# A change to a kernel

A Trainium2 kernel in Tile. Each change is traced through the code before it is run; then its result is given, and at the end why.

## The inputs

From the reference program:

~~~python
D_MODEL = 2048
BATCH = 1
SEQ = 256
DEPTH = 1
MEM_LEN = 256
HEAD_DIM = 128
MOBA_HEADS = 8
MOBA_BLOCK = 256
MOBA_TOPK = 3
MOBA_Q_CHUNK = 16
DIL_CONFIGS = ((128, 1), (512, 4), (2048, 16))
DIL_HEADS_PER_GROUP = 4
MEM_HEADS = 4
MEM_HEAD_DIM = 256
ROPE_THETA = 10000.0
RMS_EPS = 1e-6
NEG = -1e30
N_BRANCH = 3
W_A = MOBA_HEADS * HEAD_DIM
W_B_QKV = len(DIL_CONFIGS) * DIL_HEADS_PER_GROUP * HEAD_DIM
W_B_OUT = DIL_HEADS_PER_GROUP * HEAD_DIM
W_M = MEM_HEADS * MEM_HEAD_DIM
IN_SPLITS = (W_A, W_A, W_A, W_A, W_B_QKV, W_B_QKV, W_B_QKV, W_B_OUT, W_M, W_M, N_BRANCH * D_MODEL)
IN_WIDTH = sum(IN_SPLITS)
D_MIX = D_MODEL
D_LRU = D_MIX // 2
D_RET = D_MIX - D_LRU
LRU_BLOCKS = 8
LRU_BLOCK_W = D_LRU // LRU_BLOCKS
CONV_W = 4
LRU_C = 8.0
RET_HEADS = 8
RET_HD = D_RET // RET_HEADS
CHUNK = 128
ROPE_BASE = 10000.0
D_FF = ((8 * D_MODEL + 3 * 256 - 1) // (3 * 256)) * 256
EPS = 1e-6
D_IN = 2 * D_LRU + 4 * D_RET
_drawn_inputs = setup_inputs
def setup_inputs(seed=0):
    out = dict(first_inputs(seed))
    for name, value in second_inputs(seed + 1).items():
        if name != "x":
            out[name + "_2"] = value
    return out
def setup_inputs(seed=0):
    import zlib
    import numpy as np
    out = dict(_drawn_inputs(seed))
    spreads = {}
    factors = {'norm_in_g': 4.155,
     'norm_mem_g': 8.0,
     'ln1_w_2': 2.993,
     'conv_b_2': 9.186,
     'gate_a_b_2': 64.0,
     'gate_x_b_2': 64.0,
     'ret_gn_w_2': 6.805,
     'ln2_w_2': 3.998,
     'final_norm_w_2': 7.622}
    for name, (base, spread) in spreads.items():
        noise = np.random.default_rng([zlib.crc32(name.encode()), seed]).standard_normal(out[name].shape)
        drawn = base * np.exp(spread * noise) if base else spread * noise
        out[name] = __import__('jax').numpy.asarray(drawn.astype(out[name].dtype))
    for name, factor in factors.items():
        out[name] = (out[name] * factor).astype(out[name].dtype)
    return out
~~~

## The kernel

This version passes the check below.

~~~python
from collections import deque
from contextlib import ExitStack
import numpy as np
import concourse.bass as bass
import concourse.tile as tile
from concourse import mybir
from concourse._compat import with_exitstack
F32 = mybir.dt.float32
F32R = mybir.dt.float32r
AF = mybir.ActivationFunctionType
ALU = mybir.AluOpType
AX = mybir.AxisListType
P = 128
S = 256
D = 2048
NT = 2
KD = D // P
NCH = 4
EPS = 1e-6
DFF = 5632
NSLOT = 26
RBUFS = 4
TBUFS = 2
PATTERN = "SDSD"
PC = {}
_o = 0
for _n, _w in (("gmem", 16), ("gin", 16), ("gfin", 16), ("ln1", 16), ("ln2", 16), ("convw", 32),
               ("convb", 8), ("ba", 8), ("bx", 8), ("lam", 8), ("gn", 8)):
    PC[_n] = (_o, _w)
    _o += _w
NPAR = _o
CC = {}
_o = 0
for _n, _w in (("ident", 128), ("mask", 768), ("cos", 128), ("sin", 128)):
    CC[_n] = (_o, _w)
    _o += _w
NCONST = _o
@with_exitstack
def two_blocks(ctx: ExitStack, tc: tile.TileContext, x, xT, mem, memT, w_in, w_mem_kv, w_proj_a,
               w_proj_b, w_proj_m, w_out, w_in2, gaw, gxw, w_out2, w_gate, w_up, w_down,
               params, gfin_row, wfin_row, consts, decay, out):
    nc = tc.nc
    cp = ctx.enter_context(tc.tile_pool(name="cp", bufs=1))
    wp = ctx.enter_context(tc.tile_pool(name="wp", bufs=4))
    sp = ctx.enter_context(tc.tile_pool(name="sp", bufs=NSLOT))
    tp = ctx.enter_context(tc.tile_pool(name="tp", bufs=2))
    pp = ctx.enter_context(tc.tile_pool(name="pp", bufs=8, space=bass.MemoryType.PSUM))
    V = nc.vector
    A = nc.scalar
    def slot(shape, name, dt=F32):
        return sp.tile(shape, dt, tag="s4", name=name)
    def w512(name, shape=(P, 512)):
        return tp.tile(list(shape), F32, tag="w512", name=name, bufs=5)
    def small(shape, name, bufs=2):
        return tp.tile(shape, F32, tag=name, name=name, bufs=bufs)
    def f32(ap):
        return ap.bitcast(F32)
    def bank(name, shape=(P, 512)):
        return pp.tile(list(shape), F32, tag="ps", name=name)
    urgent = deque()
    queue = deque()
    done = set()
    def later(key, *pieces, q=queue):
        for i, p in enumerate(pieces):
            q.append((key if i == len(pieces) - 1 else None, p))
    def soon(key, *pieces):
        later(key, *pieces, q=urgent)
    def pause():
        pass
    def issue():
        key, piece = (urgent or queue).popleft()
        piece()
        if key is not None:
            done.add(key)
    def need(key):
        while key not in done:
            issue()
    par = cp.tile([P, NPAR], F32, name="par")
    nc.sync.dma_start(par, params)
    cst = cp.tile([P, NCONST], F32, name="cst")
    ident = cst[:, 0:P]
    mask = cst[:, CC["mask"][0]:CC["mask"][0] + 768].rearrange("p (a b) -> p a b", a=2)
    causal = mask[:, 1, 0:P]
    cosT = cst[:, CC["cos"][0]:CC["cos"][0] + 128].rearrange("p (t d) -> p t d", t=2)
    sinT = cst[:, CC["sin"][0]:CC["sin"][0] + 128].rearrange("p (t d) -> p t d", t=2)
    mhalf = cp.tile([P, 8], F32, name="mhalf")
    V.memset(mhalf, -0.5)
    def pc(name, i=0, n=1):
        o = PC[name][0] + i
        return par[:, o:o + n]
    class Lhs:
        def __init__(self):
            self.chunks = []
        def add(self, name):
            hi = slot([P, 4, S], name + "h", F32R)
            lo = slot([P, 4, S], name + "l", F32R)
            key = f"{name}#{len(done)}#{len(queue)}#{len(urgent)}#{len(self.chunks)}"
            self.chunks.append((hi, lo, key))
            return self.chunks[-1]
        def __call__(self, kt):
            hi, lo, key = self.chunks[kt // 4]
            need(key)
            return hi[:, kt % 4], lo[:, kt % 4]
    def gemm(name, w, r0, nk, col0, lhs, fine=False, tail=False, rate=1):
        ps = [bank(name) for _ in range(NT)]
        n_tail = 8 if tail else 0
        held = []
        def products(kt, t, hi, lo):
            xh, xl = lhs(kt)
            c = slice(t * P, (t + 1) * P)
            nc.tensor.matmul(ps[t], xh[:, c], hi, start=(kt == 0), stop=False)
            nc.tensor.matmul(ps[t], xh[:, c], lo, start=False, stop=False)
            nc.tensor.matmul(ps[t], xl[:, c], hi, start=False, stop=(kt == nk - 1))
        for g in range(0, nk, 4):
            n4 = min(4, nk - g)
            raw = wp.tile([P, 4, 512], F32, tag="raw", name="raw", bufs=RBUFS)
            cuts = (0, 1, 2, 4) if fine and g == 0 else (0, n4)
            if fine and g:
                lhs(g)
            for a, b in zip(cuts, cuts[1:]):
                if fine and g == 0:
                    lhs.fetch(0, a, b)
                nc.sync.dma_start(
                    raw[:, a:b],
                    w[r0 + (g + a) * P:r0 + (g + b) * P, col0:col0 + 512].rearrange("(k p) n -> p k n", p=P))
            for h in range(0, n4, 2):
                hi = wp.tile([P, 2, 512], F32R, tag="hi", name="hi")
                lo = wp.tile([P, 2, 512], F32R, tag="lo", name="lo")
                cuts = (0, 1, 2) if fine and g + h == 0 else (0, 2)
                for a, b in zip(cuts, cuts[1:]):
                    A.activation(hi[:, a:b], raw[:, h + a:h + b], AF.Copy)
                    V.tensor_tensor(out=lo[:, a:b], in0=raw[:, h + a:h + b], in1=f32(hi[:, a:b]), op=ALU.subtract)
                for k in range(2):
                    kt = g + h + k
                    if kt >= nk - n_tail:
                        held.append((kt, hi[:, k], lo[:, k]))
                        continue
                    for t in range(NT):
                        products(kt, t, hi[:, k], lo[:, k])
                for _ in range(rate):
                    if urgent or queue:
                        issue()
        for t in range(NT):
            for kt, hi, lo in held:
                products(kt, t, hi, lo)
        return ps
    FORM = {"1": 0, "2": 1, "4": 2, "5": 3, "6": 4, "3": 5, "7": 6}
    class Forms:
        def __init__(self):
            self.chunks = []
        def add(self, kind, name):
            if kind == "S":
                tiles = [[slot([P, 8, P], f"{name}{x}", F32R) for x in "hl"] for _ in range(2)]
            else:
                tiles = [slot([P, 4, S], f"{name}{x}", F32R) for x in "hl"]
                tiles.append(slot([P, 2, 4, P], f"{name}d", F32R))
            key = f"{name}#{len(done)}#{len(queue)}#{len(urgent)}#{len(self.chunks)}"
            self.chunks.append((kind, tiles, key))
            return self.chunks[-1]
        def __call__(self, q):
            need(self.chunks[q][2])
            return self.chunks[q]
    def a_tile(name, n):
        return tp.tile([P, n, P], F32, tag="pt", name=name)
    def next_forms(lhs, kind, name, src, gains):
        _, tiles, key = lhs.add(kind, name)
        def block(t, k):
            return src[:, t, k * P:(k + 1) * P]
        def piece(h):
            k1, k2 = 2 * h, 2 * h + 1
            a = a_tile("fa", 8)
            order = (((1, k1), (0, k1), (0, k2), (1, k2)) if kind == "S" else
                     ((0, k1), (1, k1), (0, k2), (1, k2)))
            ty = transposed("trm", [block(t, k) for t, k in order])
            for i, k in ((0, k1), (1, k2)):
                A.activation(flat(a[:, 2 * i:2 * i + 2]), ty[:, i * S:(i + 1) * S], AF.Copy, scale=gains[:, k:k + 1])
            if kind == "S":
                for o, i0, i1 in ((4, 0, 3), (5, 1, 4), (6, 2, 5), (7, 0, 1)):
                    V.tensor_tensor(out=a[:, o], in0=a[:, i0], in1=a[:, i1], op=ALU.subtract)
                split(tiles[h][0][:, 0:7], tiles[h][1][:, 0:7], a[:, 1:8])
            else:
                V.tensor_tensor(out=a[:, 4:6], in0=a[:, 0:4:2], in1=a[:, 1:4:2], op=ALU.subtract)
                split(flat(tiles[0][:, k1:k1 + 2]), flat(tiles[1][:, k1:k1 + 2]), flat(a[:, 0:4]))
                split(tiles[2][:, 0, k1:k1 + 2], tiles[2][:, 1, k1:k1 + 2], a[:, 4:6])
        soon(key, lambda: piece(0), lambda: piece(1))
    def gemm2(name, wa, ca, wb, cb, lhs, c11, c21):
        kinds = [c[0] for c in lhs.chunks]
        assert kinds[0] == "S" and kinds[-1] == "D"
        left = {b: 2 * kinds.count("S") + (4 * kinds.count("D") if b in "2345" else 0) for b in "1234567"}
        ps = {}
        def product(b, xh, xl, hi, lo):
            first = b not in ps
            if first:
                ps[b] = bank(name + b)
            left[b] -= 1
            nc.tensor.matmul(ps[b], xh, hi, start=first, stop=False)
            nc.tensor.matmul(ps[b], xh, lo, start=False, stop=False)
            nc.tensor.matmul(ps[b], xl, hi, start=False, stop=(left[b] == 0))
        def two_parts(src):
            hi = wp.tile([P, 2, 512], F32R, tag="hi", name="hi")
            lo = wp.tile([P, 2, 512], F32R, tag="lo", name="lo")
            split(hi, lo, src)
            return hi, lo
        def side():
            if urgent or queue:
                issue()
        def seven(tiles, ra, rb):
            def form(b, src):
                hi, lo = two_parts(src)
                for h in range(2):
                    product(b, tiles[h][0][:, FORM[b]], tiles[h][1][:, FORM[b]], hi[:, h], lo[:, h])
            b11, b21, b12, b22 = ra[:, 0::2], ra[:, 1::2], rb[:, 0::2], rb[:, 1::2]
            t1 = tp.tile([P, 2, 512], F32, tag="prob", name="t1", bufs=TBUFS)
            form("1", b11)
            V.tensor_tensor(out=t1, in0=b11, in1=b12, op=ALU.add)
            form("2", b21)
            form("5", t1)
            side()
            t3 = plus("t3", b12, b22, True)
            form("3", b22)
            t2 = plus("t2", t1, b22, True)
            side()
            form("7", t3)
            side()
            form("6", t2)
            t4 = plus("t4", t2, b21, True)
            form("4", t4)
            side()
        def direct(tiles, ra, rb, last):
            xh, xl, xd = tiles
            for raw, banks in ((ra, "24"), (rb, "53")):
                parts = []
                for h in range(2):
                    parts.append(two_parts(raw[:, 2 * h:2 * h + 2]))
                    side()
                def x(b, k, part):
                    if b == "3":
                        return xd[:, part, k]
                    t = 0 if b == "2" else 1
                    return (xh, xl)[part][:, k, t * P:(t + 1) * P]
                steps = [(b, k) for b in banks for k in range(4)] if last else [(b, k) for k in range(4) for b in banks]
                for b, k in steps:
                    hi, lo = parts[k // 2]
                    product(b, x(b, k, 0), x(b, k, 1), hi[:, k % 2], lo[:, k % 2])
        p1 = v = w = None
        for q, kind in enumerate(kinds):
            ra, rb = [wp.tile([P, 4, 512], F32, tag="raw", name="raw", bufs=RBUFS) for _ in range(2)]
            for raw, wt, c in ((ra, wa, ca), (rb, wb, cb)):
                nc.sync.dma_start(raw, wt[q * 512:(q + 1) * 512, c:c + 512].rearrange("(k p) n -> p k n", p=P))
            tiles = lhs(q)[1]
            if kind == "S":
                seven(tiles, ra, rb)
            else:
                direct(tiles, ra, rb, q == len(kinds) - 1)
            if left["1"] == 0 and p1 is None:
                p1, v, w = w512("p1"), w512("vv"), w512("ww")
                A.activation(p1, ps["1"], AF.Copy)
                V.tensor_tensor(out=v, in0=ps["6"], in1=p1, op=ALU.subtract)
                V.tensor_tensor(out=w, in0=ps["7"], in1=v, op=ALU.add)
        V.tensor_tensor(out=c11, in0=ps["2"], in1=p1, op=ALU.add)
        V.tensor_tensor(out=c21, in0=ps["4"], in1=w, op=ALU.subtract)
        V.tensor_tensor(out=v, in0=ps["5"], in1=v, op=ALU.add)
        V.tensor_tensor(out=w, in0=ps["5"], in1=w, op=ALU.add)
        V.tensor_tensor(out=v, in0=ps["3"], in1=v, op=ALU.add)
        return v, w
    def plus(name, a, b, inplace):
        if inplace:
            nc.gpsimd.dma_start(a, b, accum_op=ALU.add)
            return a
        t = tp.tile([P, 2, 512], F32, tag="prob", name=name, bufs=TBUFS)
        V.tensor_tensor(out=t, in0=a, in1=b, op=ALU.add)
        return t
    def square_sum(src, acc):
        junk = w512("junk")
        A.activation(junk, src, AF.Square, accum_out=acc)
    def rstd_from(ss, name, r=None):
        n = ss.shape[1]
        v = small([P, n], name + "v", 1)
        V.reduce_sum(v, ss, axis=AX.X)
        V.tensor_scalar(out=v, in0=v, scalar1=1.0 / D, scalar2=EPS, op0=ALU.mult, op1=ALU.add)
        if r is None:
            r = cp.tile([P, n], F32, name=name)
        nc.gpsimd.tensor_tensor(out=r, in0=v, in1=mhalf[:, 0:n], op=ALU.pow)
        return r
    def half_of(r, name):
        h = cp.tile([P, NT], F32, name=name)
        V.tensor_scalar(out=h, in0=r, scalar1=0.5, scalar2=None, op0=ALU.mult)
        return h
    def split(hi, lo, src, gain=None):
        if gain is None:
            A.activation(hi, src, AF.Copy)
            V.tensor_tensor(out=lo, in0=src, in1=f32(hi), op=ALU.subtract)
        else:
            A.activation(hi, src, AF.Copy, scale=gain)
            V.scalar_tensor_tensor(out=lo, in0=src, scalar=gain, in1=f32(hi), op0=ALU.mult, op1=ALU.subtract)
    def flat(ap):
        return ap.rearrange("p k s -> p (k s)")
    def transposed(name, blocks):
        ps = bank(name)
        for i, b in enumerate(blocks):
            nc.tensor.transpose(ps[:, i * P:(i + 1) * P], b, ident)
        return ps
    def next_lhs(lhs, name, src, gains=None, gain=None):
        hi, lo, key = lhs.add(name)
        def piece(k2):
            ty = transposed("trm", [src[:, t, (2 * k2 + k) * P:(2 * k2 + k + 1) * P]
                                    for k in range(2) for t in range(NT)])
            d = slice(2 * k2, 2 * k2 + 2)
            if gains is None:
                split(flat(hi[:, d]), flat(lo[:, d]), ty, gain)
            else:
                for k in range(2):
                    n = 2 * k2 + k
                    split(hi[:, n], lo[:, n], ty[:, k * S:(k + 1) * S], gains[:, n:n + 1])
        soon(key, lambda: piece(0), lambda: piece(1))
    def load_T(src, gname, nm, apart=False):
        lhs = Lhs()
        raws = {}
        def fetch(c, a=0, b=4):
            if c not in raws:
                raws[c] = slot([P, 4, S], nm + "raw")
            nc.sync.dma_start(raws[c][:, a:b],
                              src[c * 512 + a * P:c * 512 + b * P].rearrange("(k p) s -> p k s", p=P))
        lhs.fetch = fetch
        for c in range(NCH):
            hi, lo, key = lhs.add(f"{nm}{c}")
            def piece(c=c, hi=hi, lo=lo):
                if c or not apart:
                    fetch(c)
                for k in range(4):
                    split(hi[:, k], lo[:, k], raws[c][:, k], pc(gname, 4 * c + k))
            later(key, piece)
        return lhs
    def token_stats(src, nm, key, r, hr):
        ss = small([P, NT, NCH], nm + "ss", 1)
        def piece(c):
            t_ = slot([P, NT, 512], nm + "tok")
            nc.sync.dma_start(t_, src.rearrange("(t p) d -> p t d", p=P)[:, :, c * 512:(c + 1) * 512])
            for t in range(NT):
                square_sum(t_[:, t], ss[:, t, c:c + 1])
        def last():
            rstd_from(ss, nm + "r", r)
            if hr is not None:
                V.tensor_scalar(out=hr, in0=r, scalar1=0.5, scalar2=None, op0=ALU.mult)
        later(key, *[lambda c=c: piece(c) for c in range(NCH)], last)
    def evac_T(ps, r, dst):
        for t in range(NT):
            tmp = w512("ev")
            A.activation(tmp, ps[t], AF.Copy, scale=r[:, t:t + 1])
            def piece(t=t, tmp=tmp):
                tr = transposed("trq", [tmp[:, i * P:(i + 1) * P] for i in range(4)])
                A.activation(dst[:, :, t * P:(t + 1) * P], tr.rearrange("p (k c) -> p k c", k=4), AF.Copy)
            soon(None, piece)
    def evac_v(ps, r, name):
        dst = slot([P, NT, 512], name)
        for t in range(NT):
            A.activation(dst[:, t], ps[t], AF.Copy, scale=r[:, t:t + 1])
        return dst
    def evac_silu(ps, hr, name):
        dst = slot([P, NT, 512], name)
        for t in range(NT):
            th = w512("th")
            A.activation(th, ps[t], AF.Tanh, scale=hr[:, t:t + 1])
            V.scalar_tensor_tensor(out=dst[:, t], in0=th, scalar=1.0, in1=ps[t], op0=ALU.add, op1=ALU.mult)
        return dst
    def rope_tables(r, nm):
        cs = cp.tile([P, NT, 64], F32, name=nm + "c", tag="ropec")
        sn = cp.tile([P, NT, 64], F32, name=nm + "s", tag="ropes")
        for t in range(NT):
            V.tensor_scalar(out=cs[:, t], in0=cosT[:, t], scalar1=r[:, t:t + 1], scalar2=None, op0=ALU.mult)
            V.tensor_scalar(out=sn[:, t], in0=sinT[:, t], scalar1=r[:, t:t + 1], scalar2=None, op0=ALU.mult)
        return cs, sn
    def evac_rope(ps, tables, name):
        cs, sn = tables
        dst = slot([P, 4, S], name)
        for t in range(NT):
            src = ps[t].rearrange("p (h e d) -> p h e d", h=4, e=2)
            a = w512("ra", (P, 4, 2, 64))
            b = w512("rb", (P, 4, 2, 64))
            ct = cs[:, t].unsqueeze(1).unsqueeze(1).to_broadcast([P, 4, 2, 64])
            st = sn[:, t].unsqueeze(1).to_broadcast([P, 4, 64])
            V.tensor_tensor(out=a, in0=src, in1=ct, op=ALU.mult)
            V.tensor_tensor(out=b[:, :, 0], in0=src[:, :, 1], in1=st, op=ALU.mult)
            V.tensor_tensor(out=b[:, :, 1], in0=src[:, :, 0], in1=st, op=ALU.mult)
            V.tensor_tensor(out=a[:, :, 0], in0=a[:, :, 0], in1=b[:, :, 0], op=ALU.subtract)
            V.tensor_tensor(out=a[:, :, 1], in0=a[:, :, 1], in1=b[:, :, 1], op=ALU.add)
            def piece(t=t, a=a):
                tr = transposed("trq", [a[:, i].rearrange("p e d -> p (e d)") for i in range(4)])
                A.activation(dst[:, :, t * P:(t + 1) * P], tr.rearrange("p (k c) -> p k c", k=4), AF.Copy)
            soon(None, piece)
        return dst
    def prob_tile(name):
        return tp.tile([P, 768], F32, tag="prob", name=name, bufs=TBUFS)
    def pt_tile(name):
        return tp.tile([P, 768], F32, tag="pt", name=name)
    def inverse(l, hr, shape, name):
        rl = small(shape, name)
        V.reciprocal(rl, l)
        if len(shape) == 2:
            V.tensor_tensor(out=rl, in0=rl, in1=hr, op=ALU.mult)
        else:
            V.tensor_tensor(out=rl, in0=rl, in1=hr.unsqueeze(1).to_broadcast(shape), op=ALU.mult)
        return rl
    r_mem = cp.tile([P, NT], F32, name="r_mem")
    r_x = cp.tile([P, NT], F32, name="r_x")
    hr_x = cp.tile([P, NT], F32, name="hr_x")
    lm = load_T(memT, "gmem", "mn", apart=True)
    later(None, lambda: nc.sync.dma_start(cst, consts))
    mkT, mv, qmT, zm = [], [], [], []
    pm = [gemm("mk", w_mem_kv, 0, KD, 0, lm, fine=True)]
    token_stats(mem, "mem", "r_mem", r_mem, None)
    pm.append(gemm("mk", w_mem_kv, 0, KD, 512, lm))
    need("r_mem")
    for c in range(2):
        mkT.append(slot([P, 4, S], "mkT"))
        evac_T(pm[c], r_mem, mkT[c])
    lx = load_T(xT, "gin", "hn")
    token_stats(x, "x", "r_x", r_x, hr_x)
    for c in range(2):
        mv.append(evac_v(gemm("mv", w_mem_kv, 0, KD, 1024 + c * 512, lm), r_mem, "mv"))
    for c in range(2):
        ps = gemm("qm", w_in, 0, KD, 9216 + c * 512, lx)
        need("r_x")
        qmT.append(slot([P, 4, S], "qmT"))
        evac_T(ps, r_x, qmT[c])
    for c in range(2):
        zm.append(evac_silu(gemm("zm", w_in, 0, KD, 10240 + c * 512, lx), hr_x, "zm"))
    tabs = rope_tables(r_x, "rx")
    def mem_attention(lhs, c):
        scale = 256.0 ** -0.5
        hi, lo, key = lhs.add(f"ym{c}")
        st = {}
        def scores():
            sc = [bank("scm", (P, NT, S)) for _ in range(2)]
            for i in range(2):
                for t in range(NT):
                    for k in range(2):
                        nc.tensor.matmul(sc[i][:, t], qmT[c][:, 2 * i + k, t * P:(t + 1) * P],
                                         mkT[c][:, 2 * i + k], start=(k == 0), stop=(k == 1))
            mx = small([P, 2, NT], "mx")
            for i in range(2):
                V.reduce_max(mx[:, i], sc[i], axis=AX.X)
            nb = small([P, 2, NT], "nb")
            V.tensor_scalar(out=nb, in0=mx, scalar1=-scale, scalar2=None, op0=ALU.mult)
            l = small([P, 2, NT], "l")
            pr = tp.tile([P, 2, NT, S], F32, tag="prob", name="probm", bufs=TBUFS)
            for i in range(2):
                for t in range(NT):
                    A.activation(pr[:, i, t], sc[i][:, t], AF.Exp, scale=scale, bias=nb[:, i, t:t + 1],
                                 accum_out=l[:, i, t:t + 1])
            st["pr"] = pr
            st["rl"] = inverse(l, hr_x, [P, 2, NT], "rl")
        def turn(i):
            pr = st["pr"]
            tr = transposed("trp", [pr[:, i, t, m * P:(m + 1) * P] for m in range(2) for t in range(NT)])
            pt = pt_tile("ptm")
            A.activation(pt[:, 0:512], tr, AF.Copy)
            st["pt"] = pt
        def values(i):
            pt, rl = st["pt"], st["rl"]
            o = bank("om", (P, NT, S))
            for t in range(NT):
                for m in range(2):
                    nc.tensor.matmul(o[:, t], pt[:, m * S + t * P:m * S + (t + 1) * P],
                                     mv[c][:, m, i * S:(i + 1) * S], start=(m == 0), stop=(m == 1))
            y = w512("ym", (P, NT, S))
            for t in range(NT):
                V.scalar_tensor_tensor(out=y[:, t], in0=o[:, t], scalar=rl[:, i, t:t + 1],
                                       in1=zm[c][:, t, i * S:(i + 1) * S], op0=ALU.mult, op1=ALU.mult)
            st["y"] = y
        def finish(i):
            y = st["y"]
            ty = transposed("trm", [y[:, t, k * P:(k + 1) * P] for k in range(2) for t in range(NT)])
            d = slice(2 * i, 2 * i + 2)
            split(flat(hi[:, d]), flat(lo[:, d]), ty)
        later(None, scores)
        for i in range(2):
            later(key if i else None, lambda i=i: turn(i), lambda i=i: values(i), lambda i=i: finish(i))
    ym = Lhs()
    for c in range(2):
        mem_attention(ym, c)
    qa, ka, va, za = [], [], [], []
    for c in range(2):
        qa.append(evac_rope(gemm("qa", w_in, 0, KD, c * 512, lx), tabs, "qaT"))
        ka.append(evac_rope(gemm("ka", w_in, 0, KD, 1024 + c * 512, lx), tabs, "kaT"))
        va.append(evac_v(gemm("va", w_in, 0, KD, 2048 + c * 512, lx), r_x, "va"))
    for c in range(2):
        za.append(evac_silu(gemm("za", w_in, 0, KD, 3072 + c * 512, lx), hr_x, "za"))
    def causal_attention(hi, lo, c, hp, key):
        scale = 128.0 ** -0.5
        st = {}
        def scores():
            sc = [bank("sca") for _ in range(2)]
            for i in range(2):
                h = 2 * hp + i
                nc.tensor.matmul(sc[i][:, 0:P], qa[c][:, h, 0:P], ka[c][:, h, 0:P], start=True, stop=True)
                nc.tensor.matmul(sc[i][:, P:3 * P], qa[c][:, h, P:S], ka[c][:, h, :], start=True, stop=True)
            for i in range(2):
                for b in (0, 2):
                    blk = sc[i][:, b * P:(b + 1) * P]
                    V.tensor_tensor(out=blk, in0=blk, in1=causal, op=ALU.add)
            mx = small([P, 2, NT], "mx")
            for i in range(2):
                V.reduce_max(mx[:, i, 0:1], sc[i][:, 0:P], axis=AX.X)
                V.reduce_max(mx[:, i, 1:2], sc[i][:, P:3 * P], axis=AX.X)
            nb = small([P, 2, NT], "nb")
            V.tensor_scalar(out=nb, in0=mx, scalar1=-scale, scalar2=None, op0=ALU.mult)
            l = small([P, 2, NT], "l")
            pr = prob_tile("proba")
            for i in range(2):
                for t, (b, e) in enumerate(((0, P), (P, 3 * P))):
                    A.activation(pr[:, i * 384 + b:i * 384 + e], sc[i][:, b:e], AF.Exp, scale=scale,
                                 bias=nb[:, i, t:t + 1], accum_out=l[:, i, t:t + 1])
            st["pr"] = pr
            st["rl"] = inverse(l, hr_x, [P, 2, NT], "rl")
            st["pt"] = pt_tile("pta")
        def turn(i):
            pr, pt = st["pr"], st["pt"]
            tr = transposed("trp", [pr[:, i * 384 + b * P:i * 384 + (b + 1) * P] for b in range(3)])
            A.activation(pt[:, i * 384:(i + 1) * 384], tr[:, 0:384], AF.Copy)
        def values():
            pt, rl = st["pt"], st["rl"]
            o = bank("oa", (P, 2, NT, P))
            for i in range(2):
                hc = slice((2 * hp + i) * P, (2 * hp + i + 1) * P)
                pb = pt[:, i * 384:(i + 1) * 384]
                nc.tensor.matmul(o[:, i, 0], pb[:, 0:P], va[c][:, 0, hc], start=True, stop=True)
                nc.tensor.matmul(o[:, i, 1], pb[:, P:2 * P], va[c][:, 0, hc], start=True, stop=False)
                nc.tensor.matmul(o[:, i, 1], pb[:, 2 * P:3 * P], va[c][:, 1, hc], start=False, stop=True)
            y = w512("ya", (P, 2, NT, P))
            for i in range(2):
                h = 2 * hp + i
                for t in range(NT):
                    V.scalar_tensor_tensor(out=y[:, i, t], in0=o[:, i, t], scalar=rl[:, i, t:t + 1],
                                           in1=za[c][:, t, h * P:(h + 1) * P], op0=ALU.mult, op1=ALU.mult)
            st["y"] = y
        def finish():
            y = st["y"]
            ty = transposed("trm", [y[:, i, t] for i in range(2) for t in range(NT)])
            d = slice(2 * hp, 2 * hp + 2)
            split(flat(hi[:, d]), flat(lo[:, d]), ty)
        later(key, scores, lambda: turn(0), lambda: turn(1), values, finish)
    ya = Lhs()
    for c in range(2):
        hi, lo, key = ya.add(f"ya{c}")
        for hp in range(2):
            causal_attention(hi, lo, c, hp, key if hp else None)
    merged = [slot([P, NT, 512], f"mg{c}") for c in range(NCH)]
    def branch(gcol, w_proj, nk, lhs, first):
        for c in range(NCH):
            pg = gemm("gate", w_in, 0, KD, 11264 + gcol * D + c * 512, lx)
            th = tp.tile([P, NT, 512], F32, tag="thg", name="thg", bufs=1)
            for t in range(NT):
                A.activation(th[:, t], pg[t], AF.Tanh, scale=hr_x[:, t:t + 1])
            pp = gemm("proj", w_proj, 0, nk, c * 512, lhs)
            for t in range(NT):
                if first:
                    V.scalar_tensor_tensor(out=merged[c][:, t], in0=th[:, t], scalar=1.0, in1=pp[t],
                                           op0=ALU.add, op1=ALU.mult)
                else:
                    tmp = w512("br")
                    V.scalar_tensor_tensor(out=tmp, in0=th[:, t], scalar=1.0, in1=pp[t],
                                           op0=ALU.add, op1=ALU.mult)
                    V.tensor_tensor(out=merged[c][:, t], in0=merged[c][:, t], in1=tmp, op=ALU.add)
            yield c
    for _ in branch(2, w_proj_m, 8, ym, True):
        pass
    qb, kb, vb = [], [], []
    for g in range(3):
        qb.append(evac_rope(gemm("qb", w_in, 0, KD, 4096 + g * 512, lx), tabs, "qbT"))
        kb.append(evac_rope(gemm("kb", w_in, 0, KD, 5632 + g * 512, lx), tabs, "kbT"))
        vb.append(evac_v(gemm("vb", w_in, 0, KD, 7168 + g * 512, lx), r_x, "vb"))
    zb = evac_silu(gemm("zb", w_in, 0, KD, 8704, lx), hr_x, "zb")
    def dilated_attention(hi, lo, j, key):
        scale = 128.0 ** -0.5
        st = {}
        pts = [None, None]
        def scores(t):
            if t == 0:
                st["l"] = small([P, NT], "lb")
            sc = {k + 1 - t: bank("scb") for k in range(t + 1)}
            for k in range(t + 1):
                d = k + 1 - t
                for g in range(3):
                    nc.tensor.matmul(sc[d][:, g * P:(g + 1) * P], qb[g][:, j, t * P:(t + 1) * P],
                                     kb[g][:, j, k * P:(k + 1) * P], start=True, stop=True)
            b = 1 - t
            for d in range(b, 2):
                V.tensor_tensor(out=sc[d][:, 0:384], in0=sc[d][:, 0:384], in1=mask[:, d], op=ALU.add)
            mx = small([P, 2], "mxb")
            for d in range(b, 2):
                V.reduce_max(mx[:, d:d + 1], sc[d][:, 0:384], axis=AX.X)
            if t:
                V.tensor_tensor(out=mx[:, 1:2], in0=mx[:, 0:1], in1=mx[:, 1:2], op=ALU.max)
            nb = small([P, 1], "nbb")
            V.tensor_scalar(out=nb, in0=mx[:, 1:2], scalar1=-scale, scalar2=None, op0=ALU.mult)
            pr = prob_tile("probb")
            ls = small([P, 2], "lsb")
            for d in range(b, 2):
                A.activation(pr[:, d * 384:(d + 1) * 384], sc[d][:, 0:384], AF.Exp, scale=scale, bias=nb,
                             accum_out=ls[:, d:d + 1] if t else st["l"][:, t:t + 1])
            if t:
                V.tensor_tensor(out=st["l"][:, 1:2], in0=ls[:, 0:1], in1=ls[:, 1:2], op=ALU.add)
            st["pr"] = pr
            pts[t] = pt_tile("ptb")
        def turn(t, d):
            pr, pt = st["pr"], pts[t]
            tr = transposed("trp", [pr[:, d * 384 + g * P:d * 384 + (g + 1) * P] for g in range(3)])
            A.activation(pt[:, d * 384:(d + 1) * 384], tr[:, 0:384], AF.Copy)
        def values():
            rl = inverse(st["l"], hr_x, [P, NT], "rlb")
            o = bank("ob")
            for t in range(NT):
                mm = [(k + 1 - t, g, k) for k in range(t + 1) for g in range(3)]
                for n, (d, g, k) in enumerate(mm):
                    nc.tensor.matmul(o[:, t * P:(t + 1) * P], pts[t][:, d * 384 + g * P:d * 384 + (g + 1) * P],
                                     vb[g][:, k, j * P:(j + 1) * P], start=(n == 0), stop=(n == len(mm) - 1))
            y = w512("yb", (P, NT, 256))
            for t in range(NT):
                V.scalar_tensor_tensor(out=y[:, t, 0:P], in0=o[:, t * P:(t + 1) * P], scalar=rl[:, t:t + 1],
                                       in1=zb[:, t, j * P:(j + 1) * P], op0=ALU.mult, op1=ALU.mult)
            st["y"] = y
        def finish():
            y = st["y"]
            ty = transposed("trm", [y[:, t, 0:P] for t in range(NT)])
            split(hi[:, j], lo[:, j], ty[:, 0:S])
        later(key, lambda: scores(0), lambda: turn(0, 1), lambda: scores(1), lambda: turn(1, 0),
              lambda: turn(1, 1), values, finish)
    yb = Lhs()
    hi, lo, key = yb.add("yb")
    for j in range(4):
        dilated_attention(hi, lo, j, key if j == 3 else None)
    for _ in branch(0, w_proj_a, 8, ya, False):
        pass
    mg = Lhs()
    for c in branch(1, w_proj_b, 4, yb, False):
        next_lhs(mg, f"mgT{c}", merged[c], gain=0.5)
    gg = cp.tile([P, 16], F32, name="gg")
    V.tensor_tensor(out=gg, in0=pc("gfin", 0, 16), in1=pc("ln1", 0, 16), op=ALU.mult)
    x1 = []
    lu = Lhs()
    ss1 = small([P, NT, NCH], "ss1", 1)
    ss2 = small([P, NT, NCH], "ss2", 1)
    for c in range(NCH):
        xr = slot([P, NT, 512], "xres")
        nc.sync.dma_start(xr, x.rearrange("(t p) d -> p t d", p=P)[:, :, c * 512:(c + 1) * 512])
        gf = w512("gfb")
        nc.sync.dma_start(gf, gfin_row[:, c * 512:(c + 1) * 512].to_broadcast([P, 512]))
        ps = gemm("wo", w_out, 0, KD, c * 512, mg)
        x1c = slot([P, NT, 512], f"x1{c}")
        for t in range(NT):
            V.tensor_tensor(out=x1c[:, t], in0=ps[t], in1=xr[:, t], op=ALU.add)
        next_lhs(lu, f"u{c}", x1c, gains=gg[:, 4 * c:4 * c + 4])
        def piece(c=c, x1c=x1c, gf=gf):
            for t in range(NT):
                square_sum(x1c[:, t], ss1[:, t, c:c + 1])
                V.tensor_tensor(out=x1c[:, t], in0=x1c[:, t], in1=gf, op=ALU.mult)
                square_sum(x1c[:, t], ss2[:, t, c:c + 1])
        later(f"x1s{c}", piece)
        x1.append(x1c)
    r1 = cp.tile([P, NT], F32, name="r1")
    rr = cp.tile([P, NT], F32, name="rr")
    hrr = cp.tile([P, NT], F32, name="hrr")
    def between():
        rstd_from(ss1, "r1", r1)
        v2 = small([P, NT], "v2", 1)
        V.reduce_sum(v2, ss2, axis=AX.X)
        V.tensor_tensor(out=v2, in0=v2, in1=r1, op=ALU.mult)
        V.tensor_tensor(out=v2, in0=v2, in1=r1, op=ALU.mult)
        V.tensor_scalar(out=v2, in0=v2, scalar1=1.0 / D, scalar2=EPS, op0=ALU.mult, op1=ALU.add)
        r2 = small([P, NT], "r2", 1)
        nc.gpsimd.tensor_tensor(out=r2, in0=v2, in1=mhalf[:, 0:NT], op=ALU.pow)
        V.tensor_tensor(out=rr, in0=r1, in1=r2, op=ALU.mult)
        V.tensor_scalar(out=hrr, in0=rr, scalar1=0.5, scalar2=None, op0=ALU.mult)
    later("rr", between)
    c8 = cp.tile([P, 8], F32, name="c8")
    nc8 = cp.tile([P, 8], F32, name="nc8")
    nba = cp.tile([P, 8], F32, name="nba")
    hbx = cp.tile([P, 8], F32, name="hbx")
    wa = slot([P, 8, P], "wa")
    wx = slot([P, 8, P], "wx")
    def lru_params():
        nc.sync.dma_start(wa, gaw.rearrange("n c d -> c n d"))
        nc.sync.dma_start(wx, gxw.rearrange("n c d -> c n d"))
        lam = pc("lam", 0, 8)
        e_ = cp.tile([P, 8], F32, name="lam_e")
        V.scalar_tensor_tensor(out=e_, in0=lam, scalar=-1.0, in1=lam, op0=ALU.mult, op1=ALU.max)
        A.activation(e_, e_, AF.Exp, scale=-1.0)
        den = cp.tile([P, 8], F32, name="lam_d")
        V.tensor_scalar(out=den, in0=e_, scalar1=2.0, scalar2=None, op0=ALU.add)
        V.reciprocal(den, den)
        z_ = cp.tile([P, 8], F32, name="lam_z")
        V.tensor_tensor(out=z_, in0=e_, in1=den, op=ALU.mult)
        z2 = cp.tile([P, 8], F32, name="lam_z2")
        V.tensor_tensor(out=z2, in0=z_, in1=z_, op=ALU.mult)
        pl = cp.tile([P, 8], F32, name="lam_p")
        V.tensor_scalar(out=pl, in0=z2, scalar1=1.0 / 17.0, scalar2=None, op0=ALU.mult)
        for k in range(7, 0, -1):
            V.scalar_tensor_tensor(out=pl, in0=pl, scalar=1.0 / (2 * k + 1), in1=z2, op0=ALU.add, op1=ALU.mult)
        V.scalar_tensor_tensor(out=pl, in0=pl, scalar=1.0, in1=z_, op0=ALU.add, op1=ALU.mult)
        mn = cp.tile([P, 8], F32, name="lam_m")
        V.tensor_scalar(out=mn, in0=lam, scalar1=0.0, scalar2=8.0, op0=ALU.min, op1=ALU.mult)
        V.scalar_tensor_tensor(out=c8, in0=pl, scalar=-16.0, in1=mn, op0=ALU.mult, op1=ALU.add)
        V.tensor_scalar(out=nc8, in0=c8, scalar1=-1.0, scalar2=None, op0=ALU.mult)
        V.tensor_scalar(out=nba, in0=pc("ba", 0, 8), scalar1=-1.0, scalar2=None, op0=ALU.mult)
        V.tensor_scalar(out=hbx, in0=pc("bx", 0, 8), scalar1=0.5, scalar2=None, op0=ALU.mult)
    def lru(ps, c):
        u = slot([P, 4, S], f"lu{c}")
        a = slot([P, 4, S], f"la{c}")
        q = slot([P, 4, S], f"lq{c}")
        tk = []
        for t in range(NT):
            tmp = w512("ev")
            A.activation(tmp, ps[t], AF.Copy, scale=rr[:, t:t + 1])
            tk.append(tmp)
        def conv(k2):
            tr = transposed("trc", [tk[t][:, (2 * k2 + k) * P:(2 * k2 + k + 1) * P]
                                    for k in range(2) for t in range(NT)])
            for k in range(2):
                n = 2 * k2 + k
                b = 4 * c + n
                xs = tr[:, k * S:(k + 1) * S]
                V.tensor_scalar(out=u[:, n], in0=xs, scalar1=pc("convw", 24 + b), scalar2=pc("convb", b),
                                op0=ALU.mult, op1=ALU.add)
                for s in range(1, 4):
                    V.scalar_tensor_tensor(out=u[:, n, s:S], in0=xs[:, 0:S - s], scalar=pc("convw", (3 - s) * 8 + b),
                                           in1=u[:, n, s:S], op0=ALU.mult, op1=ALU.add)
        def gates(n):
            b = 4 * c + n
            pg = bank("pg", (P, 2, S))
            nc.tensor.matmul(pg[:, 0], wa[:, b], u[:, n], start=True, stop=True)
            nc.tensor.matmul(pg[:, 1], wx[:, b], u[:, n], start=True, stop=True)
            r_ = tp.tile([P, S], F32, tag="lr", name="lr", bufs=1)
            A.activation(r_, pg[:, 0], AF.Exp, scale=-1.0, bias=nba[:, b:b + 1])
            i_ = w512("li", (P, S))
            A.activation(i_, pg[:, 1], AF.Tanh, scale=0.5, bias=hbx[:, b:b + 1])
            V.tensor_scalar(out=r_, in0=r_, scalar1=1.0, scalar2=None, op0=ALU.add)
            V.reciprocal(r_, r_)
            V.scalar_tensor_tensor(out=u[:, n], in0=i_, scalar=1.0, in1=u[:, n], op0=ALU.add, op1=ALU.mult)
            def decays():
                A.activation(a[:, n], r_, AF.Exp, scale=c8[:, b:b + 1])
                A.activation(r_, r_, AF.Tanh, scale=nc8[:, b:b + 1])
                V.tensor_tensor(out=q[:, n], in0=a[:, n], in1=a[:, n], op=ALU.mult)
                V.scalar_tensor_tensor(out=q[:, n], in0=q[:, n], scalar=1.0, in1=r_, op0=ALU.add, op1=ALU.mult)
            queue.extendleft(((None, pause), (None, decays), (None, pause)))
        def root():
            A.activation(q, q, AF.Sqrt)
        def scan(n):
            V.tensor_tensor(out=q[:, n], in0=q[:, n], in1=u[:, n], op=ALU.mult)
            V.tensor_tensor_scan(out=u[:, n], data0=a[:, n], data1=q[:, n], initial=0.0, op0=ALU.mult, op1=ALU.add)
        later(f"lru{c}", lambda: conv(0), pause, lambda: conv(1), pause, *[lambda n=n: gates(n) for n in range(4)], root,
              *[lambda n=n: scan(n) for n in range(4)])
        return u
    later("lrup", lru_params)
    hl = []
    for c in range(2):
        ps = gemm("lx", w_in2, 0, KD, c * 512, lu)
        need("rr")
        hl.append(lru(ps, c))
    dec = slot([P, 4, S], "dec0"), slot([P, 4, S], "dec1")
    for i in range(2):
        nc.sync.dma_start(dec[i], decay[:, 4 * i:4 * i + 4])
    tabs2 = rope_tables(rr, "rr")
    on = []
    def retention(c):
        onc = slot([P, NT, 512], f"on{c}")
        for hp in range(2):
            st = {}
            def scores(hp=hp, st=st):
                sT = prob_tile("sret")
                sc = [bank("scr") for _ in range(2)]
                for i in range(2):
                    h = 2 * hp + i
                    nc.tensor.matmul(sc[i][:, 0:S], rk[c][:, h, 0:P], rq[c][:, h, :], start=True, stop=True)
                    nc.tensor.matmul(sc[i][:, S:S + P], rk[c][:, h, P:S], rq[c][:, h, P:S], start=True, stop=True)
                for i in range(2):
                    h = 2 * hp + i
                    V.tensor_tensor(out=sT[:, i * 384:i * 384 + S], in0=sc[i][:, 0:S], in1=dec[c][:, h], op=ALU.mult)
                    V.tensor_tensor(out=sT[:, i * 384 + S:(i + 1) * 384], in0=sc[i][:, S:S + P],
                                    in1=dec[c][:, h, 0:P], op=ALU.mult)
                st["s"] = sT
            def values(hp=hp, st=st):
                sT = st["s"]
                o = bank("or", (P, 2, NT, P))
                for i in range(2):
                    hc = slice((2 * hp + i) * P, (2 * hp + i + 1) * P)
                    s_ = sT[:, i * 384:(i + 1) * 384]
                    nc.tensor.matmul(o[:, i, 0], s_[:, 0:P], rv[c][:, 0, hc], start=True, stop=True)
                    nc.tensor.matmul(o[:, i, 1], s_[:, P:S], rv[c][:, 0, hc], start=True, stop=False)
                    nc.tensor.matmul(o[:, i, 1], s_[:, S:S + P], rv[c][:, 1, hc], start=False, stop=True)
                bs = small([P, 4, 6], "bn")
                mvv = small([P, 4, 2], "mvv")
                for i in range(2):
                    for t in range(NT):
                        V.bn_stats(bs[:, 2 * i + t], o[:, i, t])
                        V.bn_aggr(mvv[:, 2 * i + t], bs[:, 2 * i + t])
                rs = small([P, 4], "rs")
                V.tensor_scalar(out=rs, in0=mvv[:, :, 1], scalar1=EPS, scalar2=None, op0=ALU.add)
                nc.gpsimd.tensor_tensor(out=rs, in0=rs, in1=mhalf[:, 0:4], op=ALU.pow)
                V.tensor_tensor(out=rs.rearrange("p (i t) -> p i t", i=2), in0=rs.rearrange("p (i t) -> p i t", i=2),
                                in1=hrr.unsqueeze(1).to_broadcast([P, 2, NT]), op=ALU.mult)
                for i in range(2):
                    h = 2 * hp + i
                    for t in range(NT):
                        V.tensor_scalar(out=onc[:, t, h * P:(h + 1) * P], in0=o[:, i, t],
                                        scalar1=mvv[:, 2 * i + t, 0:1], scalar2=rs[:, 2 * i + t:2 * i + t + 1],
                                        op0=ALU.subtract, op1=ALU.mult)
            later(f"on{c}" if hp else None, scores, pause, values)
        return onc
    rq, rk, rv = [], [], []
    for c in range(2):
        rq.append(evac_rope(gemm("rq", w_in2, 0, KD, 2048 + c * 512, lu), tabs2, "rqT"))
        rk.append(evac_rope(gemm("rk", w_in2, 0, KD, 3072 + c * 512, lu), tabs2, "rkT"))
        rv.append(evac_v(gemm("rv", w_in2, 0, KD, 4096 + c * 512, lu), rr, "rv"))
        on.append(retention(c))
    y2 = Lhs()
    GC = 0.7978845608028654
    def gelu_branch(c):
        ps = gemm("lg", w_in2, 0, KD, 1024 + c * 512, lu)
        gl = slot([P, NT, 512], "gl")
        for t in range(NT):
            g = gl[:, t]
            A.activation(g, ps[t], AF.Copy, scale=rr[:, t:t + 1])
            g2 = w512("g2")
            A.activation(g2, ps[t], AF.Square, scale=rr[:, t:t + 1])
            V.tensor_scalar(out=g2, in0=g2, scalar1=0.044715, scalar2=1.0, op0=ALU.mult, op1=ALU.add)
            V.tensor_tensor(out=g2, in0=g2, in1=g, op=ALU.mult)
            A.activation(g2, g2, AF.Tanh, scale=GC)
            V.scalar_tensor_tensor(out=g, in0=g2, scalar=1.0, in1=g, op0=ALU.add, op1=ALU.mult)
        hi, lo, key = y2.add(f"yl{c}")
        def piece(k2):
            need(f"lru{c}")
            ty = transposed("trm", [gl[:, t, (2 * k2 + k) * P:(2 * k2 + k + 1) * P]
                                    for k in range(2) for t in range(NT)])
            d = slice(2 * k2, 2 * k2 + 2)
            y = w512("yl")
            V.scalar_tensor_tensor(out=y, in0=flat(hl[c][:, d]), scalar=0.25, in1=ty, op0=ALU.mult, op1=ALU.mult)
            split(flat(hi[:, d]), flat(lo[:, d]), y)
        later(key, pause, pause, lambda: piece(0), lambda: piece(1))
    for c in range(2):
        gelu_branch(c)
    for c in range(2):
        sz = evac_silu(gemm("rg", w_in2, 0, KD, 5120 + c * 512, lu), hrr, "rsz")
        need(f"on{c}")
        for t in range(NT):
            V.tensor_tensor(out=sz[:, t], in0=sz[:, t], in1=on[c][:, t], op=ALU.mult)
        soon(None, pause)
        next_lhs(y2, f"yr{c}", sz, gains=pc("gn", 4 * c, 4))
    h1 = x1
    lu2 = Forms()
    ss3 = small([P, NT, NCH], "ss3", 1)
    for c in range(NCH):
        ps = gemm("wo2", w_out2, 0, KD, c * 512, y2)
        for t in range(NT):
            V.scalar_tensor_tensor(out=h1[c][:, t], in0=h1[c][:, t], scalar=r1[:, t:t + 1], in1=ps[t],
                                   op0=ALU.mult, op1=ALU.add)
        next_forms(lu2, PATTERN[c], f"u2{c}", h1[c], pc("ln2", 4 * c, 4))
        def piece(c=c):
            for t in range(NT):
                square_sum(h1[c][:, t], ss3[:, t, c:c + 1])
        later(f"h1s{c}", piece)
    r3 = cp.tile([P, NT], F32, name="r3")
    hr3 = cp.tile([P, NT], F32, name="hr3")
    hr33 = cp.tile([P, NT], F32, name="hr33")
    def r3_piece():
        rstd_from(ss3, "r3", r3)
        V.tensor_scalar(out=hr3, in0=r3, scalar1=0.5, scalar2=None, op0=ALU.mult)
        V.tensor_tensor(out=hr33, in0=hr3, in1=r3, op=ALU.mult)
    later("r3", r3_piece)
    parts = ((0, 4), (4, 4), (8, 3))
    ss4 = [small([P, 1, NCH], f"ss4{t}", 1) for t in range(NT)]
    ot = out.rearrange("(t p) d -> p t d", p=P)
    def finish_tile(t, r4):
        for c in range(NCH):
            if c % 2:
                V.tensor_scalar(out=h1[c][:, t], in0=h1[c][:, t], scalar1=r4, scalar2=None, op0=ALU.mult)
            else:
                A.activation(h1[c][:, t], h1[c][:, t], AF.Copy, scale=r4)
            (nc.sync if c % 2 else nc.scalar).dma_start(ot[:, t, c * 512:(c + 1) * 512], h1[c][:, t])
    for f0, nf in parts:
        ff = Lhs()
        for f in range(f0, f0 + nf):
            sg = tp.tile([P, NT, 512], F32, tag="thg", name="sg", bufs=1)
            ups = gemm2("gu", w_gate, f * 512, w_up, f * 512, lu2, sg[:, 0], sg[:, 1])
            need("r3")
            for t in range(NT):
                th = w512("th")
                A.activation(th, sg[:, t], AF.Tanh, scale=hr3[:, t:t + 1])
                V.scalar_tensor_tensor(out=sg[:, t], in0=th, scalar=1.0, in1=sg[:, t], op0=ALU.add, op1=ALU.mult)
                V.scalar_tensor_tensor(out=sg[:, t], in0=ups[t], scalar=hr33[:, t:t + 1], in1=sg[:, t],
                                       op0=ALU.mult, op1=ALU.mult)
            next_lhs(ff, f"ff{f}", sg)
        final = f0 + nf == 11
        for c in range(NCH):
            if final:
                fw = w512("fwb")
                nc.sync.dma_start(fw, wfin_row[:, c * 512:(c + 1) * 512].to_broadcast([P, 512]))
            ps = gemm("fd", w_down, f0 * 512, 4 * nf, c * 512, ff, tail=(final and c == NCH - 1))
            for t in range(NT):
                V.tensor_tensor(out=h1[c][:, t], in0=h1[c][:, t], in1=ps[t], op=ALU.add)
                if final:
                    square_sum(h1[c][:, t], ss4[t][:, 0, c:c + 1])
                    if c == NCH - 1:
                        r4 = rstd_from(ss4[t], f"r4{t}")
                    V.tensor_tensor(out=h1[c][:, t], in0=h1[c][:, t], in1=fw, op=ALU.mult)
                    if c == NCH - 1:
                        finish_tile(t, r4)
    assert not queue and not urgent
def _constants():
    f = np.float32
    c = np.zeros((P, NCONST), f)
    c[:, 0:P] = np.eye(P, dtype=f)
    i = np.arange(P)[:, None]
    j = np.arange(P)[None, :]
    neg = f(-1e30)
    m = np.zeros((P, 2, 3, P), f)
    m[:, 0, 0] = np.where(j >= i, 0, neg)
    m[:, 1, 0] = np.where(j <= i, 0, neg)
    for g, d in ((1, 4), (2, 16)):
        res = (i - j) % d == 0
        m[:, 0, g] = np.where(res, 0, neg)
        m[:, 1, g] = np.where(res & (j <= i), 0, neg)
    c[:, CC["mask"][0]:CC["mask"][0] + 768] = m.reshape(P, 768)
    inv = f(10000.0) ** (-np.arange(64, dtype=f) / f(64))
    ang = (np.arange(S, dtype=f)[:, None] * inv[None, :]).astype(f)
    for name, fn in (("cos", np.cos), ("sin", np.sin)):
        c[:, CC[name][0]:CC[name][0] + 128] = fn(ang).astype(f).reshape(2, P, 64).transpose(1, 0, 2).reshape(P, 128)
    h = np.arange(8, dtype=np.float64)
    lg = np.log1p(-np.exp2(-5.0 - h))
    dlt = (np.arange(S)[None, :] - np.arange(P)[:, None]).astype(np.float64)
    dec = np.where(dlt[:, None, :] >= 0, np.exp(lg[None, :, None] * np.maximum(dlt, 0)[:, None, :]), 0.0) * (128.0 ** -0.5)
    return c, np.ascontiguousarray(dec.astype(f))
_OUTS = [((1, 256, 2048), 'float32')]
def kernel(**inputs):
    import concourse.bacc as _bacc
    from concourse.bass_utils import run_bass_kernel_spmd as _run
    a = {k: np.asarray(v) for k, v in inputs.items()}
    def cols(v):
        return v.reshape(-1, P).T
    params = np.concatenate([
        cols(a["norm_mem_g"]), cols(a["norm_in_g"]), cols(a["norm_final_g"]), cols(a["ln1_w_2"]), cols(a["ln2_w_2"]),
        cols(a["conv_w_2"]), cols(a["conv_b_2"]), cols(a["gate_a_b_2"]), cols(a["gate_x_b_2"]),
        cols(a["lru_lambda_2"]), cols(a["ret_gn_w_2"])], axis=1)
    consts, decay = _constants()
    x2, m2 = a["x"][0], a["mem"][0]
    ins = {
        "x": x2, "xT": x2.T, "mem": m2, "memT": m2.T, "w_in": a["w_in"][0], "w_mem_kv": a["w_mem_kv"][0],
        "w_proj_a": a["w_proj_a"][0], "w_proj_b": a["w_proj_b"][0], "w_proj_m": a["w_proj_m"][0],
        "w_out": a["w_out"][0], "w_in2": a["w_in_2"][0], "gaw": a["gate_a_w_2"][0], "gxw": a["gate_x_w_2"][0],
        "w_out2": a["w_out_2"][0], "w_gate": a["w_ffn_gate_2"][0], "w_up": a["w_ffn_up_2"][0],
        "w_down": a["w_ffn_down_2"][0], "params": params, "gfin_row": a["norm_final_g"].reshape(1, D),
        "wfin_row": a["final_norm_w_2"].reshape(1, D), "consts": consts, "decay": decay,
    }
    nc = _bacc.Bacc("TRN2", target_bir_lowering=False, num_devices=1)
    arrays, args = {}, []
    for name, v in ins.items():
        v = np.ascontiguousarray(v)
        arrays[f"in_{name}_dram"] = v
        args.append(nc.dram_tensor(f"in_{name}_dram", v.shape, mybir.dt.from_np(v.dtype), kind="ExternalInput").ap())
    o = nc.dram_tensor("out_0_dram", (S, D), F32, kind="ExternalOutput").ap()
    with tile.TileContext(nc) as tc:
        two_blocks(tc, *args, o)
    r = _run(nc, [arrays], core_ids=[0])
    return r.results[0]["out_0_dram"].reshape(1, S, D)
~~~

## The check

Each version is built for the chip and then run in the instruction-level simulator with its race detector on. The run must end, and the outputs must be finite and agree with the reference within bounds. A version can fail by a data race, a semaphore race, a deadlock, NaN or inf, wrong values, a read of memory that it has not written, or a refusal by the build. The simulator fills memory that was never written with NaN and refuses most reads of bytes that still belong to an earlier tile. Tile gives a tile its slot at its first write; tiles of one tag take their slots in the order in which the code first writes them, while other ready work may be reordered; a deadlock over slots is found when the kernel is built. The race detector takes semaphore waits and drains, with what follows from them, as order. Queue order serves between TensorE's matmuls and transposes, except in the row-tile case below; on another engine it does not order a compute instruction's write after an earlier compute instruction's read, whatever the distance. It also counts as data races, when nothing orders them, two engines on one PSUM bank and 32-partition quadrant, reads included; two matmuls from different row tiles of one tiling mode into one bank and quadrant; and two Pool instructions in which different Q7 cores both read or both write the same 16 partitions, the cores being counted from each operand's start partition. A wait on an engine's compute instruction covers its earlier compute instructions. Most reads of SBUF or PSUM bytes last written under another tensor's name are refused, padding included.

## Change 1, to the kernel above

~~~diff
--- before.py
+++ after.py
@@ -21,7 +21,7 @@
 NSLOT = 26
 RBUFS = 4
 TBUFS = 2
-PATTERN = "SDSD"
+PATTERN = "SSSD"
 PC = {}
 _o = 0
 for _n, _w in (("gmem", 16), ("gin", 16), ("gfin", 16), ("ln1", 16), ("ln2", 16), ("convw", 32),
~~~

### Trace

1. The diff has one hunk: `PATTERN = "SDSD"` becomes `"SSSD"`. `PATTERN[c]` is read only in the `wo2` loop, by `next_forms(lu2, PATTERN[c], ...)`. Chunk c=1 of `lu2` changes kind. It touches tag `s4` (bufs `NSLOT = 26`), the piece built for chunk 1, and the path taken by `gemm2` at q=1. No pool size, PSUM tag or DRAM tensor changes.

2. Is the new string legal for `gemm2`? `assert kinds[0] == "S" and kinds[-1] == "D"` holds. `left` becomes 2·3 + 4·1 = 10 for banks 2, 3, 4, 5 and 2·3 = 6 for banks 1, 6, 7. Each `seven` call makes two products per bank, so banks 1, 6 and 7 reach 0 at q=2, where `left["1"] == 0 and p1 is None` evacuates them. `direct` at q=3 adds four to each of 2, 4, 5 and 3, giving 10. `start` and `stop` therefore fall on the first and last product. Banks stay at seven, one left of the eight for `trm`. This part closes.

3. Does chunk 1 as "S" read anything unwritten? `split(tiles[h][0][:, 0:7], tiles[h][1][:, 0:7], a[:, 1:8])` fills blocks 0 to 6 for h=0 and h=1. `FORM` indexes 0 to 6. The fa tile has eight blocks: 0 to 3 from the activations, 4 to 7 from the subtractions, each reading blocks already written (block 5 reads 1 and 4, block 6 reads 2 and 5). Every read is covered.

4. Does a second `seven` directly after the first strain `raw` or `prob`? Each q takes two `raw` of `RBUFS = 4` and two `prob` (t1 for each `seven`, with t2, t3, t4 formed in place by the accumulating DMA), so one `prob` per `seven` against `TBUFS = 2`. The q=0 tiles are read by products that do not depend on q=1. No cycle arises there.

5. Slots of tag `s4`. In `Forms.add`, kind "S" makes two pairs, four tiles of [P, 8, P], 4 KiB each; kind "D" makes hi, lo and the difference tile, three. Before: 4+3+4+3 = 14. After: 4+4+4+3 = 15. All are written in the pieces.

6. First crowded place, the `wo2` loop. `h1 = x1` holds 4, `y2` holds 4 chunks × 2 = 8, and `lu2` grows 4, 8, 12. At the c=3 gemm that is 4+8+12 = 24, within 26. The last three are written from `h1[3]`, after the final `y2` reads have produced `ps`, so `y2` can be freed for them. No cycle is shown here.

7. Second crowded place, part (0, 4) of the FFN. `h1` stays live to `finish_tile`: 4. `lu2` stays live until the `gemm2` call at f=10: 15. `ff = Lhs()` gains two tiles per f by `next_lhs(ff, f"ff{f}", sg)`: f=0 gives 2 (total 21), f=1 gives 4 (23), f=2 gives 6 (25), f=3 gives 8 (27). The old count was 4+14+8 = 26, exactly `NSLOT`. The new one is 27.

8. Could a slot come free for the 27th tile, the lo of ff3? It is first written by `split(flat(hi[:, d]), flat(lo[:, d]), ty, gain)` in the ff3 piece.
   - `ff0` to `ff2` are read by every `fd` gemm c=0..3. The c=0 gemm itself needs ff3 lo, at kt 12 to 15 through `xl`, so those reads cannot finish.
   - `h1` is read again by the residual adds and later by the output DMAs, which need `fd`.
   - `lu2` is read again by f=4 to 10. ff4's tiles take slots after ff3's in tag order, and sg has `bufs=1`, so f=10 cannot run first.

   Every holder waits on work that waits on ff3 lo.

9. Could `ff3` be dropped or delayed by the side queue? `need(key)` in `Lhs.__call__` only issues the piece earlier or later in code; the piece still precedes the products that read it. The cycle stays on any schedule. Part (4, 4) would meet the same count; part (8, 3) needs at most 4+15+6 = 25.

10. Weighing: arithmetic, banks and written bytes of the new pattern close. The slot demand of 27 against 26 is certain and independent of reordering, so it is the fault met first. As slots are assigned when the kernel is built, the forecast is that the build finds the circular wait over `s4` at the lo tile of ff3.

Verdict before the run: it deadlocks (chance of passing: 3 in 100).

### Result

The version deadlocked.

~~~text
DeadlockException: Deadlock detected!
Tile ff3l_12500 (needed by I-12527, InstTensorTensor from kernel.py::292) is waiting for a slot of tag 's4' of pool 'sp' (bufs=26); all of that tag's slots are held by ff0h_11455, ff0l_11456, ff1h_11803, ff1l_11804, ff2h_12151, ff2l_12152, ff3h_12499, u20h_10551, u20h_10553, u20l_10552, u20l_10554, u21h_10727, u21h_10729, u21l_10728, u21l_10730, u22h_10903, u22h_10905, u22l_10904, u22l_10906, u23d_11081, u23h_11079, u23l_11080, x10_7552, x11_7727, x12_7902, x13_8077.
Tile hi_12799 (needed by I-12801, InstActivation from kernel.py::131) is waiting for a slot of tag 'hi' (without tag= or offset=, a tile's tag is its name) of pool 'wp' (bufs=4); all of that tag's slots are held by hi_12621, hi_12637, hi_12761, hi_12777.
Tile raw_12937 (needed by I-12938, InstDMACopy from kernel.py::123) is waiting for a slot of tag 'raw' (without tag= or offset=, a tile's tag is its name) of pool 'wp' (bufs=4); all of that tag's slots are held by raw_12797, raw_12831, raw_12865, raw_12899.
If the tiles on a line above must be live at the same time, raise bufs= for their tag or give some of them another tag.
  line 961, in kernel: with tile.TileContext(nc) as tc:
~~~

## Trying a fix

Steps 7 and 8 found this: ff3l_12500 is the 27th tile against bufs=26, behind four h1 tiles, fifteen of lu2 and seven of ff. A repair must cap ff at three chunks; a 27th slot's 4 KiB would overrun the roughly 208 KiB of SBUF.

~~~diff
--- before.py
+++ after.py
@@ -868,5 +868,5 @@
         V.tensor_tensor(out=hr33, in0=hr3, in1=r3, op=ALU.mult)
     later("r3", r3_piece)
-    parts = ((0, 4), (4, 4), (8, 3))
+    parts = ((0, 2), (2, 3), (5, 3), (8, 3))
     ss4 = [small([P, 1, NCH], f"ss4{t}", 1) for t in range(NT)]
     ot = out.rearrange("(t p) d -> p t d", p=P)
~~~

The parts still cover f=0 to 10 once, and at most 4+15+6 = 25 tiles of s4 are live, under 26. The last part keeps (8, 3), so its held tail is unchanged. One more pass of fd adds into h1, with no new buffer. The hi and raw waits in the message should go with the s4 cycle. The remaining risk is values: a third S chunk forms more sums and differences, whose rounding has not yet been checked. Chance of passing: 82 in 100.

The patched version passed the check.

The run confirms that parts of at most three chunks fit, and that the values of `"SSSD"` hold within the bounds; the patched version was not run on a chip. The patch cures the fault, (4, 4) included, and keeps the whole change. It gives up the two parts of four chunks: there are four rounds of `fd` adds, not three. "must cap ff at three chunks" is too strong: fewer `lu2` tiles would also fit.

## Why change 1 failed

Tiles of one tag that must be live together may not outnumber `bufs`; that follows from how Tile hands out slots, as the message shows. The same lines stood in the first kernel, where 4+14+8 = 26 fitted `NSLOT` exactly, with no slot to spare for a further `lu2` tile.

On a chip. The build stops while the instructions are being ordered, so no program exists and nothing reaches a chip.

The trace in hindsight. Steps 7 and 8 decided it, with 27 against 26.

Step 4 is false in "two `prob`": with the accumulating form, each `seven` allocates only t1, so one per q of kind "S". The step's own "one `prob` per `seven`" is the right number, and its conclusion is unaffected.

The first result answers the question of step 8, whether any slot could come free: none could. Part (4, 4) was never reached in the failing version, and the patched version has no part of four chunks. No second fault showed.

To carry over. When a change alters how many tiles a long-lived object takes from a shared tag, add up every tile of that tag that must be live at the most crowded later point, here the FFN part with four `ff` chunks, and compare it with `bufs`.
